# A change to a kernel

A Trainium2 kernel in Tile. Each change is traced through the code before it is run; then its result is given, and at the end why.

## The inputs

From the reference program:

~~~python
D_MODEL = 1024
BATCH = 1
SEQ = 256
DEPTH = 2
GRID_W = 64
CTX_LEN = 256
N_MIXERS = 2
N_A_LAYERS = (DEPTH + N_MIXERS - 1) // N_MIXERS
N_B_LAYERS = DEPTH // N_MIXERS
DN_ALPHA = (2.0 * DEPTH) ** 0.25
DN_BETA = (8.0 * DEPTH) ** -0.25
LN_EPS = 1e-5
CHUNK = 128
ROWS_PER_CHUNK = CHUNK // GRID_W
A_WIDTH = D_MODEL
A_HEADS = 8
A_GROUP = A_WIDTH // A_HEADS
GLA_HEADS = 4
GLA_DK = D_MODEL // 2 // GLA_HEADS
GLA_DV = D_MODEL // GLA_HEADS
GLA_QK = GLA_HEADS * GLA_DK
GLA_V = GLA_HEADS * GLA_DV
GLA_GATE_RANK = 16
GLA_TAU = 16.0
GLA_CHUNK = 64
GLA_IN = 2 * GLA_QK + 2 * GLA_V + 2 * GLA_GATE_RANK
PEER_HEADS = 8
PEER_NKEYS = 128
PEER_EXPERTS = PEER_NKEYS * PEER_NKEYS
PEER_QDIM = 128
PEER_HALF = PEER_QDIM // 2
PEER_TOPK = 16
PEER_BLOCK = 128
CHUNK_2 = 64
PE_DIM = 256
EPS = 1e-6
M_HEADS = 4
M_DK = 256
M_DV = 256
M_QK = M_HEADS * M_DK
M_V = M_HEADS * M_DV
CONV_K = 4
R_HEADS = 4
R_DK = 256
R_DV = 512
R_QK = R_HEADS * R_DK
R_V = R_HEADS * R_DV
def setup_inputs(seed=0):
    out = dict(first_inputs(seed))
    for name, value in second_inputs(seed + 1).items():
        if name != "x":
            out[name + "_2"] = value
    return out
def setup_inputs(seed=0):
    import zlib
    import numpy as np
    out = dict(_drawn_inputs(seed))
    spreads = {}
    factors = {'ctx': 3.191,
     'c_ctx': 4.461,
     'b_mod': 3.118,
     'a_norm_g': 8.0,
     'a_norm_b': 8.0,
     'a_b_s': 22.276,
     'b_w_gate': 2.992,
     'b_gate_bias': 8.0,
     'b_gn_g': 36.356,
     'conv_b_2': 8.0,
     'm_norm_g_2': 3.063,
     'r_norm_g_2': 2.778,
     'b_ff2_2': 3.299,
     'norm3_g_2': 14.737}
    for name, (base, spread) in spreads.items():
        noise = np.random.default_rng([zlib.crc32(name.encode()), seed]).standard_normal(out[name].shape)
        drawn = base * np.exp(spread * noise) if base else spread * noise
        out[name] = __import__('jax').numpy.asarray(drawn.astype(out[name].dtype))
    for name, factor in factors.items():
        out[name] = (out[name] * factor).astype(out[name].dtype)
    return out
~~~

## The kernel

This version passes the check below. Parts that the changes do not touch are left out, as marked.

~~~python
from contextlib import ExitStack
import numpy as np
import concourse.bass as bass
import concourse.tile as tile
import concourse.bacc as bacc
from concourse import mybir
from concourse.bass_utils import run_bass_kernel_spmd
F = mybir.dt.float32
R = mybir.dt.float32r
F16 = mybir.dt.float16
U32 = mybir.dt.uint32
U8 = mybir.dt.uint8
AF = mybir.ActivationFunctionType
OP = mybir.AluOpType
AX = mybir.AxisListType.X
D = 1024
ALPHA = (2.0 * 2) ** 0.25
LN_EPS = 1e-5
RMS_EPS = 1e-6
PIECES = ((0, 44), (44, 42), (86, 42))
SUB = 22
NEG = -3.0e38
WSCALE = 16384.0
LOOK = 2
class Nil:
    def __getattr__(self, _):
        return self
    def __call__(self, *a, **k):
        return self
    def __getitem__(self, _):
        return self
NIL = Nil()
def drain(gen):
    for _ in gen:
        pass
def braid(main, n_main, side, n_side):
    done = 0.0
    for _ in main:
        done += n_side / max(n_main, 1)
        while done >= 1.0:
            done -= 1.0
            next(side, None)
        yield
    for _ in side:
        yield
class Body:
    def __init__(self, nc, tc, sb, ps, dram, order):
        self.nc, self.tc, self.sb, self.pp, self.dram = nc, tc, sb, ps, dram
        self.order = order
        self.dry = order is None
        self.asked = []
        self.cur = self.n_dma = self.n_split = self.live = 0
        self.raw, self.ready = {}, {}
        self.uid = 0
        self.mm, self.tr = nc.tensor.matmul, nc.tensor.transpose
        self.tick, self.due = 0, []
    def t(self, shape, dt=F, tag="", bufs=1):
        if self.dry:
            return NIL
        self.uid += 1
        return self.sb.tile(shape, dt, tag=tag, name=f"{tag}_{self.uid}", bufs=bufs)
    def p(self, shape, tag):
        if self.dry:
            return NIL
        self.uid += 1
        return self.pp.tile(shape, F, tag=tag, name=f"{tag}_{self.uid}", bufs={"acc": 4, "u": 2, "s": 2}[tag])
    def r4(self):
        return self.t([128, 1024], F, "r4", 3)
    def r2(self):
        return self.t([128, 512], F, "k2", 2)
    def r1(self):
        return self.t([128, 256], F, "k1", 6)
    def slot(self, shape, dt=F):
        return self.t(shape, dt, "H", 4)
    def act(self, out, in_, f=AF.Copy, **k):
        self.nc.scalar.activation(out, in_, f, **k)
    def row(self, name, off, n=1024, tile_=None):
        r = self.r4() if tile_ is None else tile_
        if not self.dry:
            a = self.dram[name]
            self.nc.sync.dma_start(r[:, :n], bass.AP(tensor=a.tensor, offset=a.offset + off, ap=[[0, 128], [1, n]]))
        return r
    def later(self, fn, n=1):
        if not self.dry:
            self.due.append((self.tick + n, fn))
    def settle(self, all_=True):
        while self.due and (all_ or any(t <= self.tick for t, _ in self.due)):
            now = [d for d in self.due if all_ or d[0] <= self.tick]
            self.due = [d for d in self.due if not (all_ or d[0] <= self.tick)]
            for _, fn in now:
                fn()
    def W(self, name, i, split=True):
        if self.dry:
            self.asked.append((name, i, split))
            return (NIL, NIL) if split else NIL
        assert self.order[self.cur] == (name, i, split)
        o = self.order
        while True:
            while self.n_dma < len(o) and self.live < 4:
                nm, j, _ = o[self.n_dma]
                raw = self.t([128, 1024], F, "raw", 4)
                self.nc.sync.dma_start(raw, self.dram[nm][j])
                self.raw[self.n_dma] = raw
                self.n_dma += 1
                self.live += 1
            if self.n_split < len(o) and self.n_split <= self.cur + LOOK and self.n_split < self.n_dma:
                if not o[self.n_split][2]:
                    if self.n_split > self.cur:
                        break
                    self.ready[self.n_split] = self.raw.pop(self.n_split)
                else:
                    raw = self.raw.pop(self.n_split)
                    h, l = self.t([128, 1024], R, "wh", 3), self.t([128, 1024], R, "wl", 3)
                    self.act(h, raw)
                    self.nc.vector.tensor_sub(l, raw, h.bitcast(F))
                    self.ready[self.n_split] = (h, l)
                self.live -= 1
                self.n_split += 1
                continue
            break
        self.tick += 1
        self.settle(False)
        got = self.ready.pop(self.cur)
        self.cur += 1
        return got
    def mm_b(self, ps, w, x, n=128, cols=slice(None)):
        (wh, wl), (xh, xl) = w, x
        for k in range(8):
            a, b = wh[:, k * n:(k + 1) * n], wl[:, k * n:(k + 1) * n]
            self.mm(ps, a, xh[:, k, cols], start=k == 0, stop=False)
            self.mm(ps, a, xl[:, k, cols], start=False, stop=False)
            self.mm(ps, b, xh[:, k, cols], start=False, stop=k == 7)
    def mm_a(self, ps, w, xh, xl, start, stop):
        wh, wl = w
        for t in range(2):
            a, b = xh[:, t * 128:(t + 1) * 128], xl[:, t * 128:(t + 1) * 128]
            for d in range(2):
                self.mm(ps[t][d], a, wh[:, d * 512:(d + 1) * 512], start=start, stop=False)
            for d in range(2):
                self.mm(ps[t][d], a, wl[:, d * 512:(d + 1) * 512], start=False, stop=False)
            for d in range(2):
                self.mm(ps[t][d], b, wh[:, d * 512:(d + 1) * 512], start=False, stop=stop)
    def accs(self):
        return [[self.p([128, 512], "acc") for _ in range(2)] for _ in range(2)]
    def gemm_a(self, name, first, x, kd=8, ps=None, split_x=None):
        ps = self.accs() if ps is None else ps
        for k in range(kd):
            self.mm_a(ps, self.W(name, first + k), x[0][:, k, :], x[1][:, k, :], k == 0, k == kd - 1)
            yield
        self.out = ps
    def run_a(self, *a, **k):
        drain(self.gemm_a(*a, **k))
        return self.out
    def xt(self, src, dst, scale=None, shift=None, nk=8, off=0, tag="s"):
        v = self.nc.vector
        pend = None
        for j in range(nk // 2):
            ps = self.p([128, 2, 256], tag)
            for k in range(2):
                for t in range(2):
                    self.tr(ps[:, k, t * 128:(t + 1) * 128], src(t, 2 * j + k), self.ident)
            h, l = dst[0][:, 2 * j:2 * j + 2, off:off + 256], dst[1][:, 2 * j:2 * j + 2, off:off + 256]
            if scale is None:
                y = ps
            else:
                y = self.t([128, 2, 256], F, "k2", 2)
                for k in range(2):
# ... lines 168 to 170 left out
                    else:
                        v.tensor_scalar(y[:, k], ps[:, k], s, shift(2 * j + k), op0=OP.mult, op1=OP.add)
            self.act(h, y)
            if pend is not None:
                v.tensor_sub(*pend)
            pend = (l, y, h.bitcast(F))
            yield
        v.tensor_sub(*pend)
    def xt_tiles(self):
        return self.t([128, 8, 256], R, "xth"), self.t([128, 8, 256], R, "xtl")
    def rstd(self, out, var, eps, n=1):
        self.nc.vector.tensor_scalar(out, var, eps, None, op0=OP.add)
        self.nc.gpsimd.tensor_tensor(out, out, self.mhalf if n == 1 else self.mhalf4, op=OP.pow)
    def norm(self, x, n=1024):
        v = self.nc.vector
        nb = max(1, n // 512)
        st, mv = self.t([128, 2, 6], F, "st", 2), self.t([128, 2], F, "mv", 2)
        for j in range(nb):
            v.bn_stats(st[:, j], x[:, j * (n // nb):(j + 1) * (n // nb)])
        v.bn_aggr(mv, st[:, :nb])
        r = self.t([128, 1], F, "rs", 2)
        self.rstd(r, mv[:, 1:2], LN_EPS)
        v.tensor_scalar(x, x, mv[:, 0:1], r, op0=OP.subtract, op1=OP.mult)
    def row_of(self, i, j, s):
        r = self.r4()
        for d in range(2):
            ps = self.p([128, 512], "s")
            for k in range(4):
                src = self.mT[:, i, j, 4 * d + k, s:s + 1]
                self.mm(ps[:, k * 128:(k + 1) * 128], src.to_broadcast([128, 128]), self.ident, start=True, stop=True)
            self.act(r[:, d * 512:(d + 1) * 512], ps)
        return r
    def consts(self):
        nc = self.nc
        self.cst = self.t([128, self.n_cst], F, "cst")
        self.col = self.t([128, self.n_col], F, "col")
        self.cT = self.t([128, 8, 2], F, "cT")
        nc.sync.dma_start(self.cT, self.dram["cT"])
        nc.sync.dma_start(self.cst, self.dram["cst"])
        nc.sync.dma_start(self.col, self.dram["col"])
        self.xl, self.xc = self.t([128, 2, 1024], F, "xl"), self.t([128, 2, 1024], F, "xc")
        self.ident = self.cst[:, 0:128]
        self.upper = self.cst[:, 128:256]
        self.iota = self.t([128, 128, 4], F16, "iota")
        self.rank = self.t([128, 16, 16], F16, "rank")
        if not self.dry:
            io = self.k1()
            nc.sync.dma_start(io[:, 0:128], self.dram["iota"])
            self.nc.vector.tensor_copy(self.iota, io[:, 0:128, None].to_broadcast([128, 128, 4]))
            self.nc.vector.tensor_copy(self.rank, io[:, 0:16, None].to_broadcast([128, 16, 16]))
        self.nc.scalar.activation(self.cT, self.cT, AF.Silu)
        self.mT = self.t([128, 2, 6, 8, 2], F, "mT")
        self.mhalf4 = self.t([128, 4], F, "mhalf")
        self.nc.vector.memset(self.mhalf4, -0.5)
        self.mhalf = self.mhalf4[:, 0:1]
    def c(self, name, a=0, n=None):
        o, w = COLS[name]
        n = w - a if n is None else n
        return self.col[:, o + a:o + a + n]
    def mods(self, i, j):
        ps = self.p([128, 8, 2], "s")
        for d in range(8):
            w = self.W(f"mod{i}", j * 8 + d, False)
            for k in range(8):
                self.mm(ps[:, d, :], w[:, k * 128:(k + 1) * 128], self.cT[:, k, :], start=k == 0, stop=k == 7)
            if d < 7:
                yield
        b = self.c("bmod", i * 48 + j * 8, 8)
        out = self.mT[:, i, j]
        self.nc.vector.tensor_tensor(out, ps, b[:, :, None].to_broadcast([128, 8, 2]) if not self.dry else NIL, op=OP.add)
        if j in (1, 4):
            self.nc.vector.tensor_scalar(out, out, 1.0, None, op0=OP.add)
        yield
    def fold(self, i, j, ln, s):
        f = self.t([128, 2, 8], F, "fold", 2)
        v = self.nc.vector
        sc, sh = self.mT[:, i, j + 1, :, s], self.mT[:, i, j, :, s]
        g, b = self.c("lngT", ln * 8, 8), self.c("lnbT", ln * 8, 8)
        v.tensor_mul(f[:, 0], g, sc)
        v.tensor_mul(f[:, 1], b, sc)
        v.tensor_add(f[:, 1], f[:, 1], sh)
        return (lambda k: f[:, 0, k:k + 1]), (lambda k: f[:, 1, k:k + 1])
    def affine(self, x, ln, eng):
        g, b = self.row("ln_g", ln * 1024), self.row("ln_b", ln * 1024)
        for t in range(2):
            eng.tensor_tensor(x[:, t], x[:, t], g, op=OP.mult)
            eng.tensor_tensor(x[:, t], x[:, t], b, op=OP.add)
    def resid(self, x, ps, g):
        v = self.nc.vector
        for t in range(2):
            tm = self.r4()
            for d in range(2):
                v.tensor_mul(tm[:, d * 512:(d + 1) * 512], ps[t][d], g[:, d * 512:(d + 1) * 512])
            v.scalar_tensor_tensor(x[:, t], x[:, t], ALPHA, tm, op0=OP.mult, op1=OP.add)
    def mixer0(self):
        v, nc = self.nc.vector, self.nc
        X = {0: self.xl, 1: self.xc}
        for s, n in ((1, "ctx"), (0, "x")):
            nc.sync.dma_start(X[s], self.dram[n])
        xh, xl = self.slot([128, 8, 512], R), self.slot([128, 8, 512], R)
        drain(self.mods(0, 0))
        drain(self.mods(0, 1))
        for s in (0, 1):
            drain(self.xt(lambda t, k: X[s][:, t, k * 128:(k + 1) * 128], (xh, xl),
                          lambda k: self.mT[:, 0, 1, k, s:s + 1], lambda k: self.mT[:, 0, 0, k, s:s + 1], off=256 * s))
        V, U = self.slot([128, 4, 1024]), self.slot([128, 4, 1024])
        def group(name, g, x):
            ps = [self.p([128, 512], "acc") for _ in range(4)]
            for kp in range(4):
                wh, wl = self.W(name, g * 4 + kp)
                for k in range(2):
                    a, b = wh[:, k * 512:(k + 1) * 512], wl[:, k * 512:(k + 1) * 512]
                    for t in range(4):
                        c = slice(t * 128, (t + 1) * 128)
                        first, last = kp + k == 0, kp == 3 and k == 1
                        self.mm(ps[t], x[0][:, 2 * kp + k, c], a, start=first, stop=False)
                        self.mm(ps[t], x[0][:, 2 * kp + k, c], b, start=False, stop=False)
                        self.mm(ps[t], x[1][:, 2 * kp + k, c], a, start=False, stop=last)
            return ps
        gr, br = self.row("a_g", 0), self.row("a_b", 0)
        sts = [self.t([128, 2, 6], F, f"mst{t}") for t in range(4)]
        for g in (2, 3):
            ps = group("ain", g, (xh, xl))
            for t in range(4):
                o = V[:, t, (g - 2) * 512:(g - 1) * 512]
                self.act(o, ps[t], AF.Gelu_apprx_tanh)
                v.bn_stats(sts[t][:, g - 2], o)
        for t in range(4):
            mv, r = self.t([128, 2], F, "mv", 2), self.t([128, 1], F, "rs", 2)
            v.bn_aggr(mv, sts[t])
            self.rstd(r, mv[:, 1:2], LN_EPS)
            v.tensor_scalar(V[:, t], V[:, t], mv[:, 0:1], r, op0=OP.subtract, op1=OP.mult)
            v.tensor_mul(V[:, t], V[:, t], gr)
            v.tensor_add(V[:, t], V[:, t], br)
        drain(self.mods(0, 2))
        ws = self.r4() if self.dry else self.r4().rearrange("p (h q) -> p h q", q=128)
        nc.sync.dma_start(ws, self.dram["wsT"])
        for g in (0, 1):
            ps = group("ain", g, (xh, xl))
            for t in range(4):
                self.act(U[:, t, g * 512:(g + 1) * 512], ps[t], AF.Gelu_apprx_tanh)
            for h in range(4 * g, 4 * g + 4):
                p = self.p([128, 4, 128], "u")
                self.mm(p, ws[:, h, :], V[:, :, h * 128:(h + 1) * 128], start=True, stop=True)
                u = U[:, :, h * 128:(h + 1) * 128]
                v.scalar_tensor_tensor(u, p, self.c("bsT", h, 1), u, op0=OP.add, op1=OP.mult)
        uh, ul = self.slot([128, 8, 512], R), self.slot([128, 8, 512], R)
        for s in (0, 1):
            drain(self.xt(lambda t, k: U[:, 2 * s + t, k * 128:(k + 1) * 128], (uh, ul), off=256 * s, tag="u"))
        gs = [self.row_of(0, 2, s) for s in range(2)]
        for g in (0, 1):
            ps = group("aout", g, (uh, ul))
            c = slice(g * 512, (g + 1) * 512)
            for t in (2, 3, 0, 1):
                s = t // 2
                tm = self.r2()
                v.tensor_mul(tm, ps[t], gs[s][:, c])
                x = X[s][:, t % 2, c]
                v.scalar_tensor_tensor(x, x, ALPHA, tm, op0=OP.mult, op1=OP.add)
            if g == 0:
                drain(self.mods(0, 3))
                drain(self.mods(0, 4))
    def hat_xt(self, x, fold, space=None):
        if space is None:
            xt = self.xt_tiles()
        else:
            sp = self.slot([128, 2, 8, 256], R)
            xt = (sp[:, 0], sp[:, 1])
        yield from self.xt(lambda t, k: x[:, t, k * 128:(k + 1) * 128], xt, *fold)
        self.xt_out = xt
    def routing(self, li, x):
        v, nc = self.nc.vector, self.nc
        pk = {n: self.t([128, 256], F16, "pk" + n) for n in ("i1", "i2", "wh", "wl")}
        self.pk = pk
        v16 = [self.t([128, 8, 2, 16], F, f"v16{t}") for t in range(2)]
        iu = [self.t([128, 8, 2, 16], U32, f"iu{t}") for t in range(2)]
        tv = [self.t([128, 8, 16], F, f"tv{t}") for t in range(2)]
        tp = [self.t([128, 8, 16], U32, f"tp{t}") for t in range(2)]
        keys = self.t([128, 256], F, "keys")
        nc.sync.dma_start(keys, self.dram["keys"][li])
        def top(val, idx, src, tmp):
            v.max(val[:, 0:8], src)
            v.max_index(idx[:, 0:8], val[:, 0:8], src)
            v.match_replace(tmp, val[:, 0:8], src, NEG)
            v.max(val[:, 8:16], tmp)
            v.max_index(idx[:, 8:16], val[:, 8:16], tmp)
        def pick(h, t, sc):
            if self.dry:
                return
            tmp = self.t([128, 256], F, "k1", 6)
            for s in range(2):
                top(v16[t][:, h, s], iu[t][:, h, s], sc[:, s * 128:(s + 1) * 128], tmp[:, s * 128:(s + 1) * 128])
            cand = self.t([128, 256], F, "k1", 6)
            for a, b, m, o in ((0, 4, 16, 0), (4, 16, 4, 64)):
                v.tensor_tensor(cand[:, o:o + (b - a) * m].rearrange("p (a b) -> p a b", b=m),
                                v16[t][:, h, 0, a:b, None].to_broadcast([128, b - a, m]),
                                v16[t][:, h, 1, None, 0:m].to_broadcast([128, b - a, m]), op=OP.add)
            top(tv[t][:, h], tp[t][:, h], cand[:, 0:112], tmp[:, 0:112])
        pend = None
        for h in range(8):
            ps = self.p([128, 256], "s")
            self.mm_b(ps, self.W(f"wq{li}", h), x)
            q = self.t([128, 256], F, "k1", 6)
            self.act(q, ps)
            yield
            for t in range(2):
                sc = self.p([128, 256], "s")
                self.mm(sc, q[:, t * 128:(t + 1) * 128], keys, start=True, stop=True)
                if pend is not None:
                    pick(*pend)
                pend = (h, t, sc)
                yield
        pick(*pend)
        for t in range(2):
            if self.dry:
                for _ in range(4):
                    yield
                continue
            pf = tp[t].rearrange("p a b -> p (a b)")
            f = self.t([128, 2, 128], F, "k1", 6)
            g = self.t([128, 2, 128], U32, "k1", 6)
            v.tensor_copy(f[:, 0], pf)
            v.tensor_scalar(g[:, 0], pf, 2, 2, op0=OP.logical_shift_right, op1=OP.logical_shift_left)
            v.tensor_copy(f[:, 1], g[:, 0])
            v.tensor_scalar(g[:, 0], pf, 15, None, op0=OP.bitwise_and)
            v.tensor_scalar(g[:, 1], pf, 4, None, op0=OP.logical_shift_right)
            gf = self.t([128, 2, 128], F, "k1", 6)
            v.tensor_copy(gf, g)
            m = self.t([128, 2, 128], F, "k1", 6)
            ab = self.t([128, 2, 128], F16, "k1", 6)
            v.tensor_scalar(m[:, 0], f[:, 0], 64.0, None, op0=OP.is_ge)
            v.tensor_scalar(m[:, 1], f[:, 1], 0.25, -12.0, op0=OP.mult, op1=OP.add)
            v.tensor_sub(f[:, 0], f[:, 0], f[:, 1])
            v.tensor_sub(m[:, 1], m[:, 1], gf[:, 1])
# ... lines 405 to 408 left out
            v.tensor_add(ab[:, 1], gf[:, 0], f[:, 0])
            idf = self.t([128, 2, 8, 16], F16, "k1", 6)
            v.tensor_copy(idf, iu[t].rearrange("p h s k -> p s h k"))
            yield
            I = self.t([128, 2, 128], F, "k1", 6)
            for s in range(2):
                oh = self.t([128, 8, 16, 16], F16, "r4", 3)
                av = ab[:, s].rearrange("p (h k) -> p h k", k=16)
                v.tensor_tensor(oh, av[:, :, None, :].to_broadcast([128, 8, 16, 16]),
                                self.rank[:, None, :, :].to_broadcast([128, 8, 16, 16]), op=OP.is_equal)
                v.tensor_tensor(oh, oh, idf[:, s, :, :, None].to_broadcast([128, 8, 16, 16]), op=OP.mult)
                for w in (8, 4, 2):
                    v.tensor_add(oh[:, :, 0:w], oh[:, :, 0:w], oh[:, :, w:2 * w])
                v.tensor_add(I[:, s].rearrange("p (h k) -> p h k", k=16), oh[:, :, 0], oh[:, :, 1])
                yield
            w = self.k1()[:, 0:128].rearrange("p (a b) -> p a b", b=16)
            v.tensor_tensor(w, tv[t], tv[t][:, :, 0:1].to_broadcast([128, 8, 16]), op=OP.subtract)
            self.act(w, w, AF.Exp)
            sm = self.t([128, 8], F, "sm")
            v.tensor_reduce(sm, w, axis=AX, op=OP.add)
            v.reciprocal(sm, sm)
            v.tensor_scalar(sm, sm, WSCALE, None, op0=OP.mult)
            v.tensor_tensor(w, w, sm[:, :, None].to_broadcast([128, 8, 16]), op=OP.mult)
            yield
            ps = self.p([128, 3, 128], "s")
            self.tr(ps[:, 0], I[:, 0], self.ident)
            self.tr(ps[:, 1], I[:, 1], self.ident)
            self.tr(ps[:, 2], w.rearrange("p a b -> p (a b)"), self.ident)
            c = slice(t * 128, (t + 1) * 128)
            v.tensor_copy(pk["i1"][:, c], ps[:, 0])
            v.tensor_copy(pk["i2"][:, c], ps[:, 1])
# ... lines 440 to 442 left out
    def up(self, li, piece, x, H):
        c0, n = PIECES[piece]
        for pr in range(n // 2):
            ps = self.p([128, 2, 256], "u")
            for j in range(2):
                self.mm_b(ps[:, j], self.W(f"u{li}", c0 + 2 * pr + j), x)
                if j == 0:
                    yield
            s, o = divmod(2 * pr, SUB)
            self.later(lambda h=H[s][:, o:o + 2, :], ps=ps: self.act(h, ps, AF.Gelu_apprx_tanh))
            yield
        self.settle()
    def gate(self, piece, H):
        v, nc = self.nc.vector, self.nc
        c0, n = PIECES[piece]
        nxt = None
        def build(t0):
            if self.dry:
                return NIL, NIL, NIL
            P = self.t([128, 2, 128, 4], F16, "k2", 2)
            q, qh, ql = (self.t([128, 2, 44, 4], F16, k, b) for k, b in (("Q", 1), ("Qh", 2), ("Ql", 2)))
            pk = {k: a[:, t0:t0 + 8].rearrange("p (g k) -> p g k", g=2)[:, :, None, :] for k, a in self.pk.items()}
            v.tensor_tensor(P, self.iota[:, None].to_broadcast([128, 2, 128, 4]),
                            pk["i1"].to_broadcast([128, 2, 128, 4]), op=OP.is_equal)
            sh = [128, 2, n, 4]
            v.tensor_tensor(q[:, :, :n], self.iota[:, None, c0:c0 + n].to_broadcast(sh), pk["i2"].to_broadcast(sh), op=OP.is_equal)
            for o, w in ((qh, "wh"), (ql, "wl")):
                v.tensor_tensor(o[:, :, :n], q[:, :, :n], pk[w].to_broadcast(sh), op=OP.mult)
            return P, qh, ql
        def mult(t0, ps):
            for s in range(2):
                a, b = s * SUB, min(n, (s + 1) * SUB)
                h = H[s][:, 0:b - a, t0:t0 + 8]
                if not self.dry:
                    v.scalar_tensor_tensor(h, ps[:, :, a:b].rearrange("p k c -> p c k"), 1.0 / WSCALE, h,
                                           op0=OP.mult, op1=OP.mult)
        nxt, pend = build(0), None
        for t0 in range(0, 256, 8):
# ... lines 481 to 484 left out
            for k in range(8):
                g, j = k // 4, k % 4
                self.mm(ps[:, k, :], P[:, g, :, j], qh[:, g, :n, j], start=True, stop=False)
                self.mm(ps[:, k, :], P[:, g, :, j], ql[:, g, :n, j], start=False, stop=True)
            if pend is not None:
                mult(*pend)
            pend = (t0, ps)
            yield
        mult(*pend)
    def down(self, li, piece, H, acc):
        c0, n = PIECES[piece]
        def prep(c):
            s, o = divmod(c, SUB)
            h, l = self.t([128, 256], R, "ah", 3), self.t([128, 256], R, "al", 3)
            self.act(h, H[s][:, o, :])
            self.nc.vector.tensor_sub(l, H[s][:, o, :], h.bitcast(F))
            return h, l
        q = [prep(0), prep(1)]
# ... lines 503 to 513 left out
        def with_side(gen, n, key):
            if key in sides:
                gen = braid(gen, n, *sides[key])
            drain(gen)
        def hs(p):
            Hs[p] = [self.slot([128, SUB, 256]) for _ in range(2)]
            return Hs[p]
        def part(gen, n):
            for _ in range(n):
                if next(gen, self) is self:
                    return
                yield
# ... lines 526 to 534 left out
    def post(self, x, acc, g, j, s):
        g = self.row_of(*g)
        yield
        v = self.nc.vector
        for t in range(2):
            tm = self.r4()
            for d in range(2):
                v.tensor_mul(tm[:, d * 512:(d + 1) * 512], acc[t][d], g[:, d * 512:(d + 1) * 512])
            v.scalar_tensor_tensor(x[:, t], x[:, t], ALPHA, tm, op0=OP.mult, op1=OP.add)
            yield
            self.norm(x[:, t])
            yield
    def bc(self, ap, shape):
        return NIL if self.dry else ap.to_broadcast(shape)
    def gla_gates(self, x, wsp):
# ... lines 550 to 555 left out
        ps = self.p([32, 256], "s")
        self.mm_b(ps, (gh, gl), x, n=32)
# ... lines 558 to 560 left out
        for d in range(2):
# ... lines 562 to 564 left out
            A, M = self.r4v(), self.r4v()
# ... lines 566 to 589 left out
            yield d
    def k1(self):
        return self.t([128, 256], F, "k1", 6)
    def r4v(self):
        r = self.r4()
        return r if self.dry else r.rearrange("p (h t) -> p h t", h=4)
    def ch(self, ap):
        return NIL if self.dry else ap.rearrange("p h (c i) -> p h c i", c=4)
    def sums(self, tot, order):
        e = self.t([128, 4, 4], F, "esum", 2)
        v = self.nc.vector
        v.memset(e[:, :, order[0]:order[0] + 1], 0.0)
        for a, b in zip(order, order[1:]):
            v.tensor_add(e[:, :, b:b + 1], e[:, :, a:a + 1], tot[:, :, a:a + 1])
        return e
    def c64(self, ap):
        return self.bc(ap[:, :, :, None], [128, 4, 4, 64])
    def gla_ctx(self, x):
        nc, v = self.nc, self.nc.vector
        A = self.slot([128, 5632])
# ... lines 610 to 620 left out
        ps = self.accs()
# ... lines 622 to 625 left out
        for d in gates:
# ... lines 627 to 631 left out
            X = self.r4v()
# ... lines 633 to 664 left out
    def gla_lat(self, x):
        nc, v = self.nc, self.nc.vector
        C = self.slot([128, 5632])
# ... lines 668 to 682 left out
        ps = self.accs()
        gv = self.gemm_a("bv", 0, x, ps=ps)
        K = []
        for d in gates:
# ... lines 687 to 691 left out
            T = self.slot([128, 5, 1024])
# ... lines 693 to 700 left out
            E = self.r4v()
# ... lines 702 to 705 left out
            E = self.r4v()
# ... lines 707 to 709 left out
            E = self.r4v()
# ... lines 711 to 738 left out
        ps = self.run_a("br", 0, x)
# ... lines 740 to 750 left out
        def att(h, d):
# ... lines 752 to 754 left out
            J = (slice(0, 128), slice(128, 256))
# ... lines 756 to 770 left out
        ps = self.accs()
# ... lines 772 to 793 left out
    def head_norm(self, ps, out, eps, scale=None):
        v, n = self.nc.vector, len(ps)
        w = 1024 // n if n == 4 else 512
        st, mv = self.t([128, 4, 6], F, "hst", 2), self.t([128, 4, 2], F, "hmv", 2)
# ... lines 798 to 817 left out
    def rms(self, x):
        xs = []
        for t in range(2):
            scr, y = self.r4(), self.r4()
            ss = self.t([128, 1], F, "rs", 2)
            self.act(scr, x[:, t], AF.Square, scale=1.0 / 32, accum_out=ss)
            self.rstd(ss, ss, RMS_EPS)
            self.nc.vector.tensor_scalar(y, x[:, t], ss, None, op0=OP.mult)
            xs.append(y)
        return xs
    def rms_xt(self, x, name, L, xt):
        xs = self.rms(x)
        drain(self.xt(lambda t, k: xs[t][:, k * 128:(k + 1) * 128], xt, lambda k: self.c(name, L * 8 + k, 1)))
        return xt
    def block2(self, L, x):
        nc, v = self.nc, self.nc.vector
        xt = self.rms_xt(x, "n1", L, self.xt_tiles())
        def view(a_, o_, n_, pat_, **k):
            return a_ if self.dry else a_[:, o_:o_ + n_].rearrange(pat_, **k)
# ... lines 837 to 849 left out
        ga, gb, gm_, gz, one = (self.k1()[0:4] for _ in range(5))
# ... lines 851 to 854 left out
        self.act(ga, ga, AF.Ln, bias=1.0)
        v.tensor_scalar(gb, gp[:, 1], bf, 0.0, op0=OP.add, op1=OP.min)
        v.tensor_sub(gb, gb, ga)
        v.tensor_tensor_scan(gz, one, gb, 0.0, op0=OP.mult, op1=OP.add)
        v.tensor_scalar(ga, gp[:, 0], bi, None, op0=OP.add)
        v.tensor_sub(ga, ga, gz)
        v.tensor_tensor_scan(gm_, one, ga, 0.0, op0=OP.mult, op1=OP.max)
        v.tensor_add(gz, gz, gm_)
        tp = self.p([128, 2, 2, 4], "s")
# ... lines 864 to 882 left out
        B = self.slot([128, 4104])
        mv = view(B, 0, 2056, "p (t h e) -> p t h e", t=2, h=4)
# ... lines 885 to 887 left out
        ps = self.run_a(f"kmv{L}", 0, xt)
# ... lines 889 to 896 left out
        ps = self.run_a(f"kmo{L}", 0, xt)
        self.gated(ps, mo, br, ng, AF.Sigmoid)
        nums = {}
        DS = []
# ... lines 901 to 951 left out
        RS = []
# ... lines 953 to 962 left out
        for g in range(2):
            br = self.row("b_in", L * N_IN + RV_OFF + g * 1024)
            ps = self.run_a(f"krv{L}", g * 8, xt)
            for t in range(2):
                for c in range(2):
                    o = slice(g * 1024 + c * 512, g * 1024 + (c + 1) * 512)
                    v.tensor_add(rv[:, t, o], ps[t][c], br[:, c * 512:(c + 1) * 512])
        for g in range(2):
            br = self.row("b_in", L * N_IN + RV_OFF + 2048 + g * 1024)
            ng = self.row("rn_g", L * 2048 + g * 1024)
            ps = self.run_a(f"krg{L}", g * 8, xt)
            self.gated(ps, rg[:, :, g * 1024:(g + 1) * 1024], br, ng, AF.Silu)
        for t in range(2):
            ps = [self.p([128, 512], "acc") for _ in range(4)]
            for h in range(4):
                e = slice(h * 512, (h + 1) * 512)
                if t == 0:
                    self.mm(ps[h], RS[h][:, 0:128], rv[:, 0, e], start=True, stop=True)
                else:
                    self.mm(ps[h], RS[h][:, 128:256], rv[:, 0, e], start=True, stop=False)
                    self.mm(ps[h], RS[h][:, 256:384], rv[:, 1, e], start=False, stop=True)
            y1, y2 = self.r4(), self.r4()
            self.head_norm(ps, [y1[:, 0:512], y1[:, 512:1024], y2[:, 0:512], y2[:, 512:1024]], RMS_EPS)
            v.tensor_mul(rg[:, t, 0:1024], rg[:, t, 0:1024], y1)
            nc.gpsimd.tensor_tensor(rg[:, t, 1024:2048], rg[:, t, 1024:2048], y2, op=OP.mult)
        G = self.slot([128, 2, 2, 1024])
        for j, nm in enumerate(("kgm", "kgr")):
            br = self.row("b_in", L * N_IN + GM_OFF + j * 1024)
            ps = self.run_a(f"{nm}{L}", 0, xt)
            self.gated(ps, G[:, j], br, None, AF.Sigmoid)
        ps = self.run_a(f"kbm{L}", 0, ym)
# ... lines 994 to 999 left out
        ps = self.run_a(f"kbr{L}", 0, (yh, yl), kd=16)
# ... lines 1001 to 1007 left out
        ps = self.run_a(f"kout{L}", 0, xm)
        self.add_to(x, ps)
        xt = self.rms_xt(x, "n2", L, self.xt_tiles())
        br = self.row("b_ff2", L * 1024)
        for t in range(2):
            nc.gpsimd.tensor_tensor(x[:, t], x[:, t], br, op=OP.add)
        acc = self.accs()
        fq = []
        for n in range(34):
            if n < 32:
                ps = self.p([128, 256], "u")
                self.mm_b(ps, self.W(f"cff{L}", n), xt)
                f, h, l = self.k1(), self.t([128, 256], R, "ah", 3), self.t([128, 256], R, "al", 3)
                self.act(f, ps, AF.Relu, bias=self.c("bff", L * 32 + n, 1))
                self.act(h, f, AF.Square)
                v.tensor_mul(f, f, f)
                v.tensor_sub(l, f, h.bitcast(F))
                fq.append((h, l))
            if n >= 2:
                h, l = fq.pop(0)
                self.mm_a(acc, self.W(f"kff{L}", n - 2), h, l, n == 2, n == 33)
        self.add_to(x, acc)
        pt = self.slot([128, 2, 2, 256], R)
        pr = self.t([128, 2, 256], F, "k2", 2)
        nc.sync.dma_start(pr, self.dram["pT"][L])
        self.act(pt[:, 0], pr)
        v.tensor_sub(pt[:, 1], pr, pt[:, 0].bitcast(F))
        pp = self.slot([128, 2, 1024])
        ps = self.run_a(f"kpe{L}", 0, (pt[:, 0], pt[:, 1]), kd=2)
# ... lines 1037 to 1040 left out
        ps = self.run_a(f"kpg{L}", 0, xt)
        for t in range(2):
            for c in range(2):
                s, o = self.r2(), slice(c * 512, (c + 1) * 512)
                self.act(s, ps[t][c], AF.Sigmoid)
                v.tensor_mul(s, s, pp[:, t, o])
                v.tensor_add(x[:, t, o], x[:, t, o], s)
    def add_to(self, x, ps):
        for t in range(2):
            for c in range(2):
                o = x[:, t, c * 512:(c + 1) * 512]
                self.nc.vector.tensor_add(o, o, ps[t][c])
    def gated(self, ps, out, br, ng, f):
        v = self.nc.vector
        for t in range(2):
            for c in range(2):
                o = out[:, t, c * 512:(c + 1) * 512]
                v.tensor_add(o, ps[t][c], br[:, c * 512:(c + 1) * 512])
                self.act(o, o, f)
            if ng is not None:
                self.nc.gpsimd.tensor_tensor(out[:, t], out[:, t], ng, op=OP.mult)
    def scores(self, p, qk, h):
        for k in range(2):
            q, kk = qk[:, 2 * h + k, :], qk[:, 8 + 2 * h + k, :]
            self.mm(p[:, 0:256], kk[:, 0:128], q, start=k == 0, stop=k == 1)
        for k in range(2):
            q, kk = qk[:, 2 * h + k, :], qk[:, 8 + 2 * h + k, :]
            self.mm(p[:, 256:384], kk[:, 128:256], q[:, 128:256], start=k == 0, stop=k == 1)
N_IN = 12296
RV_OFF = 4096 + 8 + 2048
GM_OFF = RV_OFF + 4096
COLS = {}
def _cols(parts):
    o = 0
    out = []
    for n, a in parts:
        a = a.reshape(128, -1)
        COLS[n] = (o, a.shape[1])
        o += a.shape[1]
        out.append(a)
    return np.ascontiguousarray(np.concatenate(out, axis=1))
def _tcol(a):
    return a.reshape(-1, 128).T
def _cunits(w):
    n = w.shape[1] // 128
    return np.ascontiguousarray(w.reshape(8, 128, n, 128).transpose(2, 1, 0, 3)).reshape(n, 128, 1024)
def _kunits(w):
    k, n = w.shape[0] // 128, w.shape[1] // 1024
    return np.ascontiguousarray(w.reshape(k, 128, n, 1024).transpose(2, 0, 1, 3)).reshape(n * k, 128, 1024)
def _junits(w):
    n = w.shape[1] // 512
    return np.ascontiguousarray(w.reshape(4, 2, 128, n, 512).transpose(3, 0, 2, 1, 4)).reshape(n * 4, 128, 1024)
def _tiles(x):
    return np.ascontiguousarray(x.reshape(2, 128, 1024).transpose(1, 0, 2))
STAGE = None
def body(b, out):
    nc, v = b.nc, b.nc.vector
    b.consts()
    dump = lambda x: nc.sync.dma_start(out, x)
    b.mixer0()
    for s, x in ((1, b.xc), (0, b.xl)):
# ... lines 1102 to 1108 left out
    def late1():
        yield from b.hat_xt(b.xl, b.fold(0, 3, 0, 0))
        b.affine(b.xl, 0, nc.gpsimd)
        yield
# ... lines 1113 to 1118 left out
    def mods1():
        for j in (2, 3, 4, 5):
            yield from b.mods(1, j)
    def late2():
        yield from b.hat_xt(b.xc, b.fold(1, 0, 1, 1), True)
# ... lines 1124 to 1135 left out
    ps = b.gla_lat(b.xt_out)
    drain(b.post(b.xl, ps, (1, 2, 0), None, 0))
    if STAGE == "xa1hat":
        return dump(b.xl)
    drain(b.hat_xt(b.xl, b.fold(1, 3, 2, 0)))
    b.affine(b.xl, 2, nc.gpsimd)
    acc = b.peer(1, b.xt_out)
    drain(b.post(b.xl, acc, (1, 5, 0), None, 0))
    b.affine(b.xl, 3, v)
    if STAGE == "xb1":
        return dump(b.xl)
    b.rot = b.t([128, 2048], F, "xc")
    nc.sync.dma_start(b.rot, b.dram["rot"])
    for L in range(2):
        b.block2(L, b.xl)
    fg = b.row("final_g", 0)
    xs = b.rms(b.xl)
    for t in range(2):
        v.tensor_mul(b.xl[:, t], xs[t], fg)
        nc.sync.dma_start(out[:, t], b.xl[:, t])
def kernel(**I):
    I = {k: np.asarray(v) for k, v in I.items()}
    a = {}
    f32 = np.float32
    a["x"], a["ctx"] = _tiles(I["x"][0]), _tiles(I["ctx"][0])
    a["cT"] = np.ascontiguousarray(np.stack([_tcol(I["c"][0]), _tcol(I["c_ctx"])], axis=-1))
    col = [("bmod", np.concatenate([_tcol(I["b_mod"][i]) for i in range(2)], axis=1)),
           ("lngT", np.concatenate([_tcol(I["ln_g"][i, j]) for i in range(2) for j in range(2)], axis=1)),
           ("lnbT", np.concatenate([_tcol(I["ln_b"][i, j]) for i in range(2) for j in range(2)], axis=1)),
           ("bsT", I["a_b_s"][0].T),
           ("gbT", _tcol(I["b_gate_bias"][0].reshape(-1)))]
    b2 = I["b_in_2"]
    tc2 = lambda m: np.concatenate([_tcol(m[L]) for L in range(2)], axis=1)
    col += [("n1", tc2(I["norm1_g_2"])), ("n2", tc2(I["norm2_g_2"])), ("n3", tc2(I["norm3_g_2"])),
            ("bcm", tc2(b2[:, 0:2048])), ("bcr", tc2(b2[:, 4104:6152])), ("cb", tc2(I["conv_b_2"])),
            ("cw", np.concatenate([_tcol(I["conv_w_2"][L, j]) for L in range(2) for j in range(4)], axis=1)),
            ("bff", tc2(I["b_ff1_2"]))]
    bif = np.zeros((128, 4), f32)
    for L in range(2):
        for j in range(2):
            bif[0:4, L * 2 + j] = b2[L, 4096 + 4 * j:4100 + 4 * j]
    col.append(("bif", bif))
    a["col"] = _cols(col)
    eye = np.eye(128, dtype=f32)
    r = np.arange(128)
    a["cst"] = np.ascontiguousarray(np.concatenate([
        eye, np.where(r[:, None] > r[None, :], f32(-1e30), f32(0)).astype(f32)], axis=1))
    a["iota"] = np.ascontiguousarray(np.broadcast_to(np.arange(128, dtype=f32), (128, 128)))
    for i in range(2):
        a[f"mod{i}"] = _cunits(I["w_mod"][i])
        a[f"wq{i}"] = _cunits(I["p_w_q"][i])
        a[f"u{i}"] = np.ascontiguousarray(I["p_u"][i].reshape(128, 128, 8, 128).transpose(1, 3, 2, 0)).reshape(128, 128, 1024)
        a[f"v{i}"] = np.ascontiguousarray(I["p_v"][i].reshape(128, 128, 1024).transpose(1, 0, 2))
    ky = np.zeros((2, 128, 256), f32)
    for i in range(2):
        for s in range(2):
            ky[i, s * 64:(s + 1) * 64, s * 128:(s + 1) * 128] = I["p_keys"][i, s].T
    a["keys"] = ky
    a["ain"], a["aout"] = _junits(I["a_w_in"][0]), _junits(I["a_w_out"][0])
    a["wsT"] = np.ascontiguousarray(I["a_w_s"][0].transpose(2, 0, 1))
    a["ln_g"], a["ln_b"] = I["ln_g"].reshape(-1), I["ln_b"].reshape(-1)
    a["a_g"], a["a_b"] = I["a_norm_g"].reshape(-1), I["a_norm_b"].reshape(-1)
    w = I["b_w_in"][0]
    a["bq"], a["bk"], a["bv"], a["br"] = _cunits(w[:, 0:512]), _cunits(w[:, 512:1024]), _kunits(w[:, 1024:2048]), _kunits(w[:, 2048:3072])
    a["bgl"] = np.ascontiguousarray(w[:, 3072:3104].reshape(8, 128, 32).transpose(1, 0, 2)).reshape(128, 256)
    wg = np.zeros((2, 32, 512), f32)
    for d in range(2):
        wg[d, 16 * d:16 * d + 16] = I["b_w_gate"][0, d]
    a["wg"] = wg
    a["bout"] = _kunits(I["b_w_out"][0])
    a["gn_g"] = I["b_gn_g"].reshape(-1)
    ns = np.zeros((128, 4, 128), f32)
    for h in range(4):
        ns[h, h] = -1.0
# ... lines 1210 to 1214 left out
    gam = [np.where(df >= 0, np.exp(np.maximum(df, 0) * lg[h]) / 16.0, 0.0) for h in range(4)]
    a["rot"] = np.ascontiguousarray(np.concatenate(gam + [np.cos(ang), np.sin(ang), ns.reshape(128, 512)], axis=1).astype(f32))
    w2 = I["w_in_2"]
    gif = []
    for L in range(2):
        w = w2[L]
        a[f"cm{L}"] = _cunits(w[:, 0:2048])
        a[f"kmv{L}"], a[f"kmo{L}"] = _kunits(w[:, 2048:3072]), _kunits(w[:, 3072:4096])
        gif.append(w[:, 4096:4104].reshape(8, 128, 8).transpose(1, 0, 2).reshape(128, 64))
        a[f"cr{L}"] = _cunits(w[:, 4104:6152])
        a[f"krv{L}"], a[f"krg{L}"] = _kunits(w[:, 6152:8200]), _kunits(w[:, 8200:10248])
        a[f"kgm{L}"], a[f"kgr{L}"] = _kunits(w[:, 10248:11272]), _kunits(w[:, 11272:12296])
        a[f"kbm{L}"], a[f"kbr{L}"], a[f"kout{L}"] = _kunits(I["w_bm_2"][L]), _kunits(I["w_br_2"][L]), _kunits(I["w_out_2"][L])
        a[f"cff{L}"], a[f"kff{L}"] = _cunits(I["w_ff1_2"][L]), _kunits(I["w_ff2_2"][L])
        a[f"kpg{L}"], a[f"kpe{L}"] = _kunits(I["w_pe_gate_2"][L]), _kunits(I["w_pe_2"][L])
    a["gif"] = np.stack(gif)
    a["pT"] = np.ascontiguousarray(I["p_2"][:, 0].reshape(2, 256, 2, 128).transpose(0, 3, 2, 1))
    a["b_in"], a["mn_g"], a["rn_g"] = b2.reshape(-1), I["m_norm_g_2"].reshape(-1), I["r_norm_g_2"].reshape(-1)
    a["b_ff2"], a["final_g"] = I["b_ff2_2"].reshape(-1), I["final_g_2"]
    n_cst, n_col = a["cst"].shape[1], a["col"].shape[1]
    dry = Body(NIL, NIL, NIL, NIL, NIL, None)
    dry.n_cst, dry.n_col = n_cst, n_col
    body(dry, NIL)
    nc = bacc.Bacc("TRN2", target_bir_lowering=False, num_devices=1)
    dram = {n: nc.dram_tensor(f"in_{n}", v.shape, F, kind="ExternalInput").ap() for n, v in a.items()}
    out = nc.dram_tensor("out", (128, 2, 1024), F, kind="ExternalOutput").ap()
    with tile.TileContext(nc) as tc, ExitStack() as st:
        sb = st.enter_context(tc.tile_pool(name="sb", bufs=1))
        ps = st.enter_context(tc.tile_pool(name="ps", bufs=1, space=bass.MemoryType.PSUM))
        st.enter_context(tc.manual_schedule())
        b = Body(nc, tc, sb, ps, dram, dry.asked)
        b.n_cst, b.n_col = n_cst, n_col
        body(b, out)
    used = {f"in_{n}": v for n, v in a.items()}
    res = run_bass_kernel_spmd(nc, [used], core_ids=[0])
    y = res.results[0]["out"]
    return np.ascontiguousarray(np.asarray(y).transpose(1, 0, 2)).reshape(1, 256, 1024)
~~~

## The check

Each version is built for the chip and then run in the instruction-level simulator with its race detector on. The run must end, and the outputs must be finite and agree with the reference within bounds. A version can fail by a data race, a semaphore race, a deadlock, NaN or inf, wrong values, a read of memory that it has not written, or a refusal by the build. The simulator fills memory that was never written with NaN and refuses most reads of bytes that still belong to an earlier tile. Tile gives a tile its slot at its first write; tiles of one tag take their slots in the order in which the code first writes them, while other ready work may be reordered; a deadlock over slots is found when the kernel is built.

## Change 1, to the kernel above

~~~diff
--- before.py
+++ after.py
@@ -49,7 +49,7 @@
         self.order = order
         self.dry = order is None
         self.asked = []
-        self.cur = self.n_dma = self.n_split = self.live = 0
+        self.cur = self.n_dma = self.n_split = self.live = self.ahead = 0
         self.raw, self.ready = {}, {}
         self.uid = 0
         self.mm, self.tr = nc.tensor.matmul, nc.tensor.transpose
@@ -103,21 +103,24 @@
                 self.raw[self.n_dma] = raw
                 self.n_dma += 1
                 self.live += 1
-            if self.n_split < len(o) and self.n_split <= self.cur + LOOK and self.n_split < self.n_dma:
+            if self.n_split < self.n_dma and self.ahead <= LOOK:
+                raw = self.raw.pop(self.n_split)
                 if not o[self.n_split][2]:
-                    if self.n_split > self.cur:
-                        break
-                    self.ready[self.n_split] = self.raw.pop(self.n_split)
+                    self.ready[self.n_split] = raw
                 else:
-                    raw = self.raw.pop(self.n_split)
                     h, l = self.t([128, 1024], R, "wh", 3), self.t([128, 1024], R, "wl", 3)
                     self.act(h, raw)
                     self.nc.vector.tensor_sub(l, raw, h.bitcast(F))
                     self.ready[self.n_split] = (h, l)
-                self.live -= 1
+                    self.live -= 1
+                    self.ahead += 1
                 self.n_split += 1
                 continue
             break
+        if split:
+            self.ahead -= 1
+        else:
+            self.live -= 1
         self.tick += 1
         self.settle(False)
         got = self.ready.pop(self.cur)
@@ -204,8 +207,9 @@
         nc = self.nc
         self.cst = self.t([128, self.n_cst], F, "cst")
         self.col = self.t([128, self.n_col], F, "col")
-        self.cT = self.t([128, 8, 2], F, "cT")
-        nc.sync.dma_start(self.cT, self.dram["cT"])
+        self.cT = self.t([128, 8, 32], F, "cT")
+        self.nc.vector.memset(self.cT, 0.0)
+        nc.sync.dma_start(self.cT[:, :, 0:2], self.dram["cT"])
         nc.sync.dma_start(self.cst, self.dram["cst"])
         nc.sync.dma_start(self.col, self.dram["col"])
         self.xl, self.xc = self.t([128, 2, 1024], F, "xl"), self.t([128, 2, 1024], F, "xc")
@@ -218,7 +222,7 @@
             nc.sync.dma_start(io[:, 0:128], self.dram["iota"])
             self.nc.vector.tensor_copy(self.iota, io[:, 0:128, None].to_broadcast([128, 128, 4]))
             self.nc.vector.tensor_copy(self.rank, io[:, 0:16, None].to_broadcast([128, 16, 16]))
-        self.nc.scalar.activation(self.cT, self.cT, AF.Silu)
+        self.nc.scalar.activation(self.cT[:, :, 0:2], self.cT[:, :, 0:2], AF.Silu)
         self.mT = self.t([128, 2, 6, 8, 2], F, "mT")
         self.mhalf4 = self.t([128, 4], F, "mhalf")
         self.nc.vector.memset(self.mhalf4, -0.5)
@@ -228,18 +232,27 @@
         n = w - a if n is None else n
         return self.col[:, o + a:o + a + n]
     def mods(self, i, j):
-        ps = self.p([128, 8, 2], "s")
-        for d in range(8):
-            w = self.W(f"mod{i}", j * 8 + d, False)
-            for k in range(8):
-                self.mm(ps[:, d, :], w[:, k * 128:(k + 1) * 128], self.cT[:, k, :], start=k == 0, stop=k == 7)
-            if d < 7:
-                yield
-        b = self.c("bmod", i * 48 + j * 8, 8)
-        out = self.mT[:, i, j]
-        self.nc.vector.tensor_tensor(out, ps, b[:, :, None].to_broadcast([128, 8, 2]) if not self.dry else NIL, op=OP.add)
+        v = self.nc.vector
+        ps = self.p([128, 256], "s")
+        bias = self.k1()
+        self.nc.sync.dma_start(bias, self.dram["b_mod"][i * 6 + j] if not self.dry else NIL)
+        for k in range(8):
+            w = self.W(f"mod{i}", j * 8 + k, False)
+            for g in range(4):
+                self.mm(ps[32 * g:32 * g + 32, :], self.cT[:, k, :], w[:, g * 256:(g + 1) * 256],
+                        start=k == 0, stop=k == 7, tile_position=(0, 32 * g))
+            yield
+        row = self.k1()
         if j in (1, 4):
-            self.nc.vector.tensor_scalar(out, out, 1.0, None, op0=OP.add)
+            v.scalar_tensor_tensor(row, ps, 1.0, bias, op0=OP.add, op1=OP.add)
+        else:
+            v.tensor_add(row, ps, bias)
+        tp = self.p([128, 2, 128], "s")
+        for h in range(2):
+            self.tr(tp[:, h, :], row[:, h * 128:(h + 1) * 128], self.ident)
+        if not self.dry:
+            v.tensor_copy(self.mT[:, i, j].rearrange("p (g h) s -> p g h s", h=2),
+                          tp.rearrange("p h (g r) -> p g h r", g=4)[:, :, :, 0:2])
         yield
     def fold(self, i, j, ln, s):
         f = self.t([128, 2, 8], F, "fold", 2)
@@ -288,16 +301,16 @@
                         self.mm(ps[t], x[1][:, 2 * kp + k, c], a, start=False, stop=last)
             return ps
         gr, br = self.row("a_g", 0), self.row("a_b", 0)
-        sts = [self.t([128, 2, 6], F, f"mst{t}") for t in range(4)]
+        sts = self.t([128, 4, 2, 6], F, "mst")
         for g in (2, 3):
             ps = group("ain", g, (xh, xl))
             for t in range(4):
                 o = V[:, t, (g - 2) * 512:(g - 1) * 512]
                 self.act(o, ps[t], AF.Gelu_apprx_tanh)
-                v.bn_stats(sts[t][:, g - 2], o)
+                v.bn_stats(sts[:, t, g - 2], o)
         for t in range(4):
             mv, r = self.t([128, 2], F, "mv", 2), self.t([128, 1], F, "rs", 2)
-            v.bn_aggr(mv, sts[t])
+            v.bn_aggr(mv, sts[:, t])
             self.rstd(r, mv[:, 1:2], LN_EPS)
             v.tensor_scalar(V[:, t], V[:, t], mv[:, 0:1], r, op0=OP.subtract, op1=OP.mult)
             v.tensor_mul(V[:, t], V[:, t], gr)
@@ -1159,8 +1172,10 @@
     f32 = np.float32
     a["x"], a["ctx"] = _tiles(I["x"][0]), _tiles(I["ctx"][0])
     a["cT"] = np.ascontiguousarray(np.stack([_tcol(I["c"][0]), _tcol(I["c_ctx"])], axis=-1))
-    col = [("bmod", np.concatenate([_tcol(I["b_mod"][i]) for i in range(2)], axis=1)),
-           ("lngT", np.concatenate([_tcol(I["ln_g"][i, j]) for i in range(2) for j in range(2)], axis=1)),
+    bm = np.zeros((12, 4, 32, 256), f32)
+    bm[:, :, 0] = bm[:, :, 1] = I["b_mod"].reshape(12, 4, 256)
+    a["b_mod"] = bm.reshape(12, 128, 256)
+    col = [("lngT", np.concatenate([_tcol(I["ln_g"][i, j]) for i in range(2) for j in range(2)], axis=1)),
            ("lnbT", np.concatenate([_tcol(I["ln_b"][i, j]) for i in range(2) for j in range(2)], axis=1)),
            ("bsT", I["a_b_s"][0].T),
            ("gbT", _tcol(I["b_gate_bias"][0].reshape(-1)))]
@@ -1182,7 +1197,7 @@
         eye, np.where(r[:, None] > r[None, :], f32(-1e30), f32(0)).astype(f32)], axis=1))
     a["iota"] = np.ascontiguousarray(np.broadcast_to(np.arange(128, dtype=f32), (128, 128)))
     for i in range(2):
-        a[f"mod{i}"] = _cunits(I["w_mod"][i])
+        a[f"mod{i}"] = _kunits(I["w_mod"][i])
         a[f"wq{i}"] = _cunits(I["p_w_q"][i])
         a[f"u{i}"] = np.ascontiguousarray(I["p_u"][i].reshape(128, 128, 8, 128).transpose(1, 3, 2, 0)).reshape(128, 128, 1024)
         a[f"v{i}"] = np.ascontiguousarray(I["p_v"][i].reshape(128, 128, 1024).transpose(1, 0, 2))
~~~

### Trace

1. Hunks in order.
- `__init__`: adds counter `ahead`.
- `W`: lookahead is now bounded by `ahead <= LOOK`; unsplit units keep `live` until they are fetched; tags "raw" (4), "wh"/"wl" (3).
- `consts`: `cT` grows to [128,8,32], memset, DMA into columns 0:2; Silu only on 0:2.
- `mods`: operands swapped, four column tiles in one "s" PSUM tile [128,256]; new "k1" tiles `bias`, `row`; second "s" tile `tp`; copy into `mT`; 9 yields instead of 8.
- `mixer0`: four `mst` tags merged into one [128,4,2,6] tile.
- `kernel`: new `b_mod` input, "bmod" column dropped, `mod{i}` by `_kunits`.

2. `W`, raw slots. Start: units 0-7 are unsplit mod0. Call cur=0: DMA 0-3, live=4; all four move to `ready`, n_split=4=n_dma, break; live=3; unit 0 returned. Call cur=1: DMA unit 4, live=4. Unit 4 takes the slot of unit 0, whose matmuls were issued before this call. Is an unconsumed raw tile ever overtaken? `live` counts every raw tile not yet split or fetched, the decrement comes after the loop, and the caller's four matmuls precede the next `W`. At most 4 are held. Closed by `self.live < 4`.

3. `W`, wh/wl slots. A split happens at ahead 0,1,2, so at most 3 unfetched pairs. The current unit is decremented after the loop, so it counts among the 3. The previous pair's readers are already issued, as in `mm_a`/`mm_b` straight after `W`. Three pairs fit `bufs` 3.

4. Is `ready[cur]` always present? Suppose n_split==cur at entry: no unit ≥cur is ready, so ahead=0, and live counts only raw units ≥cur; a DMA is issued if needed and the branch is taken. Boundary: cur=13 (mods(0,1)), units 16 on are split "ain". Units 13-15 hold three raw slots, 16 is loaded, split, live 3; 17 and 18 likewise; ahead=3, unit 19 stays raw, break. No missing key.

5. `cT`. The memset writes all 256 columns, the DMA overwrites 0:2, Silu works on 0:2; columns 2:32 stay 0. Tile orders memset, DMA, activation by access history. The DMA has 8-byte runs, 1024 descriptors over 128 partitions, far under 65,535. Nothing unwritten is read.

6. Matmul shapes. lhsT `cT[:, k, :]` is [128,32], rhs `w[:, g*256:(g+1)*256]` is [128,256], out `ps[32g:32g+32]` is [32,256] fp32, 1 KiB within a bank. The Trainium skill, "TensorE: Matmul & The Clock Gate", says the column tile must equal the output's start partition at 0/32/64/96; here (0,0),(0,32),(0,64),(0,96) match 0,32,64,96, row 0 matches both operands. Its XBUS note calls quadrant 3 unsupported in one table, while the same page reports 4×4 packing measured; this leaves a residual doubt, as does the builder's handling of `tile_position`, on which the Trainium skill does not say anything for fp32.

7. Do four open groups in one bank clear each other? k=0: g=0 start clears quadrant 0, g=1 quadrant 1, and so on; k=1..7 accumulate; k=7 stops. The Trainium skill, "PSUM — Partial Sum Buffer", states that `first_mm` clears only the quadrants written, that groups in different quadrants are independent, and that column tiles may share a bank; only row tiles collide. All four use row 0. The groups stay apart, and all 128×256 elements are written.

8. Values. `_kunits`: unit n*8+k holds rows 128k.., columns 1024n..; `j*8+k` picks modulation j, chunk k. `_tcol` gives `cT[p,k]`=c[128k+p]. So ps[32g+s, c] = mod_s[1024j+256g+c]. Bias: `bm[i*6+j, g, s, c]` = b_mod[i,1024j+256g+c] for s=0,1, zero elsewhere; partition 32g+s agrees. For j in (1,4), (ps+1)+bias; one PSUM input only, `bias` in SBUF from partition 0. Transposes: tp[p,h,32g+s] = mod_s[256g+128h+p], feature chunk d=2g+h. The copy writes mT[p,(g h),s] from tp[p,g,h,r=s]: g=0,h=0 gives d=0; g=1,h=1 gives d=3 = features 384+p; g=3,h=1 gives d=7. Same layout as before, three free dims, fp32 PSUM read on VectorE. `tp` is 1 KiB.

9. "bmod" removal. The only printed reader was in `mods`; `c()` reads offsets from `COLS`, so other names shift together.

10. Slots when `mods` runs alone (mixer0). "s": ps slot A, tp slot B; `xt` and `row_of` tiles before were fully read. "k1": two tiles of six. At `g == 0` of "aout", `gs` sits in "r4", untouched. No pressure here.

11. Slots when `mods` is interleaved. `mods1` runs j=2..5 of layer 1 as a generator; the `sides` wiring in `body` and `peer`, and the PSUM tag in `gate` (lines 481-484), are left out. `ps` was already held over seven yields, so its partner leaves one "s" slot to it or the passing code would not build. New: `tp` needs a second "s" slot in the step where `ps` is read by `row`; after that add, `ps` is released, so `tp` can take even its slot. New too: `bias` holds a "k1" slot over eight yields. With `routing` as partner, the head loop holds q, tmp, cand plus bias, and `routing` also keeps a pending "s" tile `sc`. `up` and `down` use neither "s" nor "k1". The extra yield makes 36 steps instead of 32; `braid` drains leftovers by `for _ in side`, while `part(gen, n)` with a fixed n would only shift the split point, and the dry pass follows the same order since the yields are unconditional. Whether the last `mT` write precedes its reader under `part` rests on unseen lines.

12. `sts`. Indices `[:, t, g-2]` and `[:, t]` give [128,6] and contiguous [128,2,6]; both halves are written at g=2,3 before `bn_aggr`. Space: four padded 48 B tiles become one of 192 B; `cT` grows 960 B; `col` shrinks 384 B. Net growth is near half a KiB; the total cannot be formed. PSUM stays 4+2+2 banks.

13. Weighing. No certain fault appears in the printed lines. Possible ones, by order met: a build refusal (tile position 96 in fp32, or SBUF space), then a slot deadlock or early `mT` read through the unseen interleave. The riskiest new access is the four groups sharing one bank, closed by `ps[32 * g:32 * g + 32, :]` with `start=k == 0` per quadrant. The version is expected to pass.

Verdict before the run: it passes the check (chance of passing: 66 in 100).

### Result

The version passed the check.

## Why change 1 passed

A near version failed with a data race:

~~~text
PsumBankConflict: PSUM bank conflict (core 0): PE WRITE(s_27_145) and the earlier PE WRITE(s_27_145) both use PSUM bank 1, partitions 0-31, and nothing orders them: the earlier instruction is PE instruction #34 and engine PE is only synchronized with PE instructions through #32. PSUM collision: two Tensor Engine matmuls from different row tiles (stationary operands at SBUF partitions 0 and 32, tiling mode 32x128) write the same PSUM bank quadrant (partitions 0-127 and 0-127) without ordering. The PE array runs different row tiles of one tiling mode concurrently; on trn2 this is NRT error 1004 (PSUM_COLLISION) at 4 or more fp32 columns per matmul and silently wrong sums at 1-2 columns.
[cut]
~~~

From that version to this one:

~~~diff
--- before.py
+++ after.py
@@ -248,9 +248,10 @@
         else:
             v.tensor_add(row, ps, bias)
-        tp = self.p([128, 8, 32], "s")
-        for d in range(8):
-            g = slice(32 * (d // 2), 32 * (d // 2) + 32)
-            self.tr(tp[:, d, :], row[g, (d % 2) * 128:(d % 2 + 1) * 128], self.ident[g, g])
-        v.tensor_copy(self.mT[:, i, j], tp[:, :, 0:2])
+        tp = self.p([128, 2, 128], "s")
+        for h in range(2):
+            self.tr(tp[:, h, :], row[:, h * 128:(h + 1) * 128], self.ident)
+        if not self.dry:
+            v.tensor_copy(self.mT[:, i, j].rearrange("p (g h) s -> p g h s", h=2),
+                          tp.rearrange("p h (g r) -> p g h r", g=4)[:, :, :, 0:2])
         yield
     def fold(self, i, j, ln, s):
~~~

The weakest place is the new "s" tile `tp` in `mods`, where several TensorE writes land in one PSUM bank.

The near version transposed 32-partition slices, `row[g, ...]` with `self.ident[g, g]`, and `g` started at `32 * (d // 2)`: 0, 0, 32, 32, 64, 64, 96, 96. Its `tp` [128,8,32] is 1 KiB per partition, one bank, and every transpose writes partitions 0-127. The message names stationary operands at SBUF partitions 0 and 32 in tiling mode 32x128. The tile `s_27_145` is likely `tp`, and the pair likely d=1 and d=2.

The rule comes from the Trainium skill, "PSUM — Partial Sum Buffer": different row tiles must not use one bank at the same time, and software has to order them. The message agrees, including error 1004 at 4 or more fp32 columns.

The passing line `self.tr(tp[:, h, :], row[:, h * 128:(h + 1) * 128], self.ident)` uses all 128 partitions, so both writes come from one row tile and program order suffices. The strided `tensor_copy` then picks columns 32g+s.

The four matmuls into `ps[32 * g:32 * g + 32, :]` stand in both versions. They are column tiles with both operands at partition 0, each in its own quadrant, which the same page allows. The result comes from the simulator; on the chip, not run.

The trace in hindsight. The forecast was right. Step 7 stated the deciding rule, "only row tiles collide", but applied it to `ps` alone. Step 8 checked the `tp` transposes for values and never asked which row tile they use; step 13 therefore named `ps` as riskiest, while the near fault lay in `tp`.

Step 11 rested on left-out lines (`sides`, `peer`, the tag in `gate`); step 12 formed no space total. The result settles, for the build and simulator only, step 6's doubt on `tile_position` (0,96) in fp32, the SBUF fit, the slot deadlock and the early `mT` read. Column tile 96 on the chip is not run.

To carry over. When a change adds TensorE matmuls or transposes that write one PSUM tile, check the start partition of each one's SBUF operands: writes from different row tiles of one tiling mode into the same bank and quadrant collide when nothing orders them, while column tiles in separate quadrants and full 128-partition operands do not.
